# A change to a kernel

A Trainium2 kernel in raw Bass. Each change is traced through the code before it is run; then its result is given, and at the end why.

## The inputs

From the reference program:

~~~python
D_MODEL = 2048
BATCH = 1
SEQ = 256
DEPTH = 1
CHUNK = 64
EPS = 1e-6
N_MOD = 9
D_FF = 5632
SSD_D_INNER = 2048
SSD_HEAD_DIM = 64
SSD_HEADS = SSD_D_INNER // SSD_HEAD_DIM
SSD_GROUPS = 8
SSD_STATE = 128
SSD_CONV = 4
SSD_XBC = SSD_D_INNER + 2 * SSD_GROUPS * SSD_STATE
ATT_HEADS = 16
ATT_KV_HEADS = 4
ATT_HEAD_DIM = 128
ATT_WIDTH = ATT_HEADS * ATT_HEAD_DIM
ATT_KV_WIDTH = ATT_KV_HEADS * ATT_HEAD_DIM
IDX_HEADS = 16
IDX_HEAD_DIM = 64
TOPK_MAX = 256
Q_BLOCK = 128
ALIBI_MAX_BIAS = 8.0
N_BRANCH = 2
IN_SPLITS = (SSD_D_INNER, SSD_XBC, SSD_HEADS, ATT_WIDTH, ATT_KV_WIDTH, ATT_KV_WIDTH,
             IDX_HEADS * IDX_HEAD_DIM, IDX_HEAD_DIM, IDX_HEADS, N_BRANCH * D_MODEL)
D_IN_PROJ = sum(IN_SPLITS)
kernel_name = 'hybrid_ssd_dsa_macaron_block'
~~~

The reference program's inputs, by name, type and shape:

~~~text
x: float32 [1, 256, 2048]
c: float32 [1, 2048]
positions: int32 [1, 256]
w_ada: float32 [1, 2048, 18432]
b_ada: float32 [1, 18432]
norm_ffn1: float32 [1, 2048]
ffn1_w1: float32 [1, 2048, 5632]
ffn1_w3: float32 [1, 2048, 5632]
ffn1_w2: float32 [1, 5632, 2048]
norm_mix: float32 [1, 2048]
w_in: float32 [1, 2048, 14448]
ssd_conv_w: float32 [1, 4, 4096]
ssd_conv_b: float32 [1, 4096]
ssd_dt_bias: float32 [1, 32]
ssd_a_log: float32 [1, 32]
ssd_d: float32 [1, 32]
ssd_norm: float32 [1, 2048]
q_norm: float32 [1, 128]
k_norm: float32 [1, 128]
w_br_ssd: float32 [1, 2048, 2048]
w_br_att: float32 [1, 2048, 2048]
w_out: float32 [1, 2048, 2048]
norm_ffn2: float32 [1, 2048]
ffn2_w1: float32 [1, 2048, 5632]
ffn2_w3: float32 [1, 2048, 5632]
ffn2_w2: float32 [1, 5632, 2048]
~~~

## The kernel

This version passes the check below. Parts that the changes do not touch are left out, as marked.

~~~python
from contextlib import ExitStack
import numpy as np
import concourse.bass as bass
from concourse import mybir
F32 = mybir.dt.float32
F32R = mybir.dt.float32r
I32 = mybir.dt.int32
ALU = mybir.AluOpType
ACT = mybir.ActivationFunctionType
AX = mybir.AxisListType
P = 128
T = 256
HALF = T // P
# ... lines 14 to 20 left out
UPB = KT // 2
# ... lines 22 to 44 left out
SSD_H = 32
GROUPS = 8
# ... lines 47 to 80 left out
def build(nc, x, c, positions, w_ada, b_ada, norm_ffn1, ffn1_w1, ffn1_w3, ffn1_w2, norm_mix, w_in,
# ... lines 82 to 86 left out
    def place(name, offset, shape, dt=F32):
        return nc.alloc_sbuf_tensor_at(name, [P, *shape], dt, offset=origin + offset)
# ... lines 89 to 92 left out
    KB = 1024
# ... lines 94 to 109 left out
    upper = place("upper", region(P * 4), [P])
# ... lines 111 to 121 left out
    dt_bias = place("dt_bias", region(SSD_H * 4), [SSD_H])
    a_exp = place("a_exp", region(SSD_H * 4), [SSD_H])
    skip = place("skip", region(SSD_H * 4), [SSD_H])
    kiT = place("kiT", region(T * 4), [T])
    wi = place("wi", region(HALF * IDX_H * 4), [HALF, IDX_H])
    dt = place("dt", region(HALF * SSD_H * 4), [HALF, SSD_H])
    dta = place("dta", region(HALF * SSD_H * 4), [HALF, SSD_H])
    fold_s = place("fold_s", base[0], [6, ADA_COLS // FOLD])
    sp_v = place("sp_v", region(HALF * SSD_H * 4), [HALF, SSD_H])
    sp_e = place("sp_e", region(HALF * SSD_H * 4), [HALF, SSD_H])
    sp_s = place("sp_s", region(HALF * SSD_H * 4), [HALF, SSD_H])
    sp_p = place("sp_p", region(HALF * SSD_H * 4), [HALF, SSD_H])
    acum = place("acum", region(3 * SSD_H * 4), [3, SSD_H])
# ... lines 135 to 147 left out
    at_temp = (base[0] + 2 * P - 1) // (2 * P) * (2 * P)
# ... lines 149 to 156 left out
    aT2_lo = place("aT2_lo", at_temp + 60 * KB, [4, T], F32R)
    norm_tmp = place("norm_tmp", at_temp + 20 * KB, [2, 2, T])
    vecs = place("vecs", at_temp + 36 * KB, [P])
    c_row = place("c_row", at_temp + 39 * KB + 64, [P])
    convs = place("convs", at_temp + 36 * KB + 512, [P])
    badas = place("badas", at_temp + 37 * KB, [2, P])
    pos_row = place("pos_row", at_temp + 38 * KB, [T], I32)
    pos_col = place("pos_col", at_temp + 39 * KB, [HALF], I32)
    xs = place("xs", at_temp + 20 * KB, [GROUPS, HALF, T])
# ... lines 166 to 171 stand in the diff
    cT = place("cT", at_temp + 60 * KB, [GROUPS, T])
    qiT = place("qiT", at_temp + 68 * KB, [IDX_H // 2, T])
    oT_hi = place("oT_hi", at_temp + 52 * KB, [KT, T], F32R)
    oT_lo = place("oT_lo", at_temp + 68 * KB, [KT, T], F32R)
    PADW = T + 4
    padded = place("padded", at_y, [2, 4, PADW])
    conv = place("conv", at_y + 9 * KB, [4, T])
    decay = place("decay", at_y, [3, 4, P])
    cb = place("cb", at_y + 6 * KB, [3, P])
# ... lines 181 to 194 left out
    banned = place("banned", at_temp + 12 * KB, [HALF, T])
    rel = place("rel", at_temp + 14 * KB, [2, HALF, T])
    mT_hi = place("mT_hi", at_temp, [4, T], F32R)
    mT_lo = place("mT_lo", at_temp + 4 * KB, [4, T], F32R)
    gate_ffn = place("gate_ffn", at_temp + 44 * KB, [QB, NB])
    rstd_row = place("rstd_row", at_temp + 52 * KB, [T])
    gate_rows = place("gate_rows", at_temp + 53 * KB, [P])
    gate_mix = place("gate_mix", at_temp + 8 * KB, [QB, NB])
    gates = (gate_ffn, gate_mix, gate_ffn)
# ... lines 204 to 209 stand in the diff
        return ctx.enter_context(nc.semaphore(name))
    raw_in = [sem(f"raw_in{k}") for k in range(RAW)]
    hi_ready = sem("hi_ready")
    split_ready = sem("split_ready")
    unit_done = sem("unit_done")
    first_in = [sem(f"first_in{k}") for k in range(ADA_DEEP)]
    ada_in = [sem(f"ada_in{k}") for k in range(ADA_RING)]
    ada_used = sem("ada_used")
    ada_taken = sem("ada_taken")
# ... lines 219 to 271 left out
    xs_ready = sem("xs_ready")
    front_in = [sem("front_in0"), sem("front_in1")]
    front_copied = sem("front_copied")
    front_turned = sem("front_turned")
    front_read = sem("front_read")
    ki_turned = sem("ki_turned")
    kiT_ready = sem("kiT_ready")
    dt_step = sem("dt_step")
    dt_exp = sem("dt_exp")
    a_exp_ready = sem("a_exp_ready")
    dta_ready = sem("dta_ready")
# ... lines 283 to 288 stand in the diff
    y_raw = sem("y_raw")
    y_step = sem("y_step")
    y_gated = sem("y_gated")
    y_squares = sem("y_squares")
    y_rstd_ready = sem("y_rstd_ready")
    y_normed = sem("y_normed")
    y_turned = sem("y_turned")
    y_hi = sem("y_hi")
    y_lo = sem("y_lo")
    index_done = sem("index_done")
    rel_ready = sem("rel_ready")
# ... lines 300 to 306 left out
    head_ready = sem("head_ready")
# ... lines 308 to 329 left out
    FRONT = MIX + UPB
    FRONT_COLS = SSD_H + G0 - KI0
    FRONT_KT = KT // 2
    FRONT_UNITS = range(FRONT, FRONT + 2)
    FRONT_END = FRONT + 2
    start = [MIX] + [FRONT_END + UPB * b for b in range(NW - 1)]
    end = [s + UPB for s in start]
    M0 = end[-1]
    M1 = M0 + 4 * UPB
    MBODY = 5 * UPB
    MEND = M1 + (QB - 1) * MBODY
# ... lines 341 to 347 stand in the diff
    Y_ADDS = [0, (FBLK - 1 + QB) * QB]
    Y_MIX = (FBLK - 1) * QB
    ffn_w = [(ffn1_w1[0], ffn1_w3[0], ffn1_w2[0]), (ffn2_w1[0], ffn2_w3[0], ffn2_w2[0])]
    ffn_norm_col = [16, 48]
    FIRST = 3 * UPB
    FIRST_ORDER = [(w, j) for j in range(UPB) for w in range(3)]
    FIRST_BANK = (0, 2, 6)
    W1_DONE = FIRST - 2
    SET_TILES = ((0, 4), (4, 4), (8, 4), (12, 4))
# ... lines 357 to 476 left out
        before = landed + ((ffn2 - merge) // 2 if slot >= 2 else 0)
# ... lines 478 to 503 left out
    def mixed_ada(n):
        if n in FRONT_UNITS:
            return None
        i, w = divmod(n - MIX if n < FRONT else n - FRONT_END + UPB, 4 * UPB)
# ... lines 508 to 516 left out
    def _(sp):
        def load_unit(n, source):
            s = n.slot(RAW)
            if n.n0 >= RAW:
                sp.wait_ge(split_ready, n.count(plus=1 - RAW))
            sp.dma_start(as2(raw[:, s, :]), source).then_inc(raw_in[s], 16)
        def load_ada(m, source):
            slot, _, free = ada_slot(m)
            if free is not None:
                sp.wait_ge(ada_used, free)
            sp.dma_start(ada_row(slot), source).then_inc(ada_in[slot], 16)
        sp.dma_start(h[:], x[0].rearrange("(s p) d -> p s d", p=P)).then_inc(x_in, 16)
        for u in range(LATE[0]):
            if u < RAW:
                sp.wait_ge(ada_used, ada_own(FIRST_UNITS_AFTER[u]))
            load_unit(At(u), early_source(u))
        for f in range(2):
# ... lines 534 to 538 left out
            for u, source in enumerate(peeled):
# ... lines 540 to 542 left out
                if i is not None:
                    e, k = divmod(i, KT)
                    e += (ADA_FIRST, ADA_FFN2)[f]
                    if f and i == 0:
                        sp.wait_ge(unit_done, n)
                    load_ada(At(e * KT + k), ada_source(e, k))
            with sp.Fori(0, TRIPS[f]) as trip:
# ... lines 550 to 553 left out
                    if f == 0 and k is not None:
                        e = ADA_FIRST + ADA_PEELED[0]
                        load_ada(At(e * KT + k, ADA_TRIP * KT, trip), ada_source(trip * ADA_TRIP + (e + k // KT), k % KT))
            pair_of_blocks = ffn_sources(f, False, FBLK - 3) + closing_sources(f)
            for u, source in enumerate(pair_of_blocks):
                load_unit(At(n + PEELED[f] + TRIPS[f] * BODY + u), source)
                k = ada_unit_after("trip", u)
                if f == 0 and k is not None:
                    e = ADA_MIX - ADA_TRIP + k // KT
                    load_ada(At(e * KT + k % KT), ada_source(e, k % KT))
# ... lines 564 to 569 stand in the diff
                    dst = raw[:, s, 0:FRONT_KT * FRONT_COLS].rearrange("p (k n) -> p k n", k=FRONT_KT)
                    sp.wait_ge(split_ready, n + 1 - RAW)
                    sp.dma_start(dst[:, :, 0:SSD_H],
                                 w_in[0][rows, DT0:DT0 + SSD_H].rearrange("(k p) n -> p k n", p=P)).then_inc(front_in[n - FRONT], 16)
                    sp.dma_start(dst[:, :, SSD_H:],
                                 w_in[0][rows, KI0:G0].rearrange("(k p) n -> p k n", p=P)).then_inc(raw_in[s], 16)
                    continue
                load_unit(At(n), mix_source(n))
                if mixed_ada(n):
                    e, k = mixed_ada(n)
# ... lines 580 to 582 left out
            sp.wait_ge(logits_ready, HEADS)
            with sp.Fori(0, QB - 1) as trip:
# ... lines 585 to 591 left out
        for q in range(QB):
            cols = slice(q * NB, (q + 1) * NB)
            sp.wait_ge(h_ready, 2 * QB + q + 1)
            sp.dma_start(out[0].rearrange("(s p) d -> p s d", p=P)[:, :, cols], h[:, :, cols]).then_inc(stored, 16)
        sp.wait_ge(stored, 16 * QB)
    @block.gpsimd
    def _(pool):
        nc.gpsimd.memset(ident[:], 0.0).then_inc(consts, 1)
        nc.gpsimd.memset(upper[:], 1.0).then_inc(consts, 1)
# ... lines 601 to 605 left out
        nc.gpsimd.affine_select(out=upper[:], in_=upper[:], compare_op=ALU.is_ge, fill=0.0, base=0,
# ... lines 607 to 614 left out
        def inverse_root(dst, mid, src, size, signal):
            nc.gpsimd.tensor_scalar(mid, src, 1.0 / size, EPS, ALU.mult, ALU.add).then_inc(mean_ready, 1)
# ... lines 617 to 619 left out
        def norm(f):
# ... lines 621 to 625 left out
            rows = rstd_row[:].rearrange("p (o t) -> p o t", o=1).broadcast_to((P, 2, T))
# ... lines 627 to 631 left out
        def gate(k):
# ... lines 633 to 635 left out
            pool.dma_start(gates[k][:].rearrange("p q (r n) -> p (q r) n", n=P),
                           gate_dram[k:k + 1].broadcast_to((P, KT, P))).then_inc(gate_ready, 16)
# ... lines 638 to 660 left out
        for n in range(MIX, M1):
            for g in range(GROUPS):
                if n == ssd_start[g] + 9:
                    pool.wait_ge(y_squares, g + 1)
                    inverse_root(y_rstd[:], y_base[:], y_sum[:], T, y_rstd_ready)
            for i, b in enumerate([at_block["k"]] + [at_block["q"] + j for j in range(4)]):
                if n == end[b] + 3:
# ... lines 668 to 675 left out
    def _(act):
# ... lines 677 to 694 left out
        def cast(n):
# ... lines 696 to 702 left out
            nc.scalar.activation(w_hi[:, n.slot(SPLIT), 0:size], raw[:, n.slot(RAW), 0:size], ACT.Copy).then_inc(hi_ready, 1)
        def small_loads():
            def spread(dst, src):
                act.dma_start(dst, src.rearrange("(o n) -> o n", o=1).broadcast_to((P, src.shape[0]))).then_inc(pos_in, 16)
# ... lines 707 to 712 left out
        def a_exp_out():
            act.wait_ge(pos_in, 16 * 5)
            nc.scalar.activation(a_exp[:], a_exp[:], ACT.Exp).then_inc(a_exp_ready, 1)
# ... lines 716 to 721 left out
        def stage(f, j):
            act.wait_ge(xn_turned, UPB * f + j + 1)
            bank = turn_bank(f, j)
            if f == 0:
                ins = nc.scalar.activation(xT_raw[:, 2 * j:2 * j + 2, :], psum[:, bank, :].rearrange("p (k t) -> p k t", k=2), ACT.Copy)
            else:
                for k in range(2):
                    ins = nc.scalar.activation(xT_raw[:, 2 * j + k, :], psum[:, bank, k * T:(k + 1) * T], ACT.Copy,
                                               scale=scale_col[:, 2 * j + k:2 * j + k + 1])
            ins.then_inc(staged, 1)
        def norm_first():
# ... lines 733 to 736 left out
            for half in range(HALF):
                nc.scalar.activation(y[:, half, :], h[:, half, :], ACT.Copy, scale=rstd[:, half:half + 1]).then_inc(xn_ready, 1)
# ... lines 739 to 755 left out
        def gate_copy(k):
            act.wait_ge(gate_turned, k + 1)
            nc.scalar.activation(gate_rows[0:KT, :], psum[0:KT, GATE_BANK[k], 0:P], ACT.Copy).then_inc(gate_copied, 1)
        def norm(f):
            act.wait_ge(row_ready, f)
            nc.scalar.activation(rstd_row[:], psum[:, 4, 0:T], ACT.Copy).then_inc(row_copied, 1)
            for j in range(UPB):
                act.wait_ge(xm_ready, UPB * f + j + 1)
                for k in range(2):
                    col = mod_cols((0, 3, 6)[f]).start + 2 * j + k
                    ins = nc.scalar.activation(xT_hi[:, 2 * j + k, :], norm_tmp[:, j % 2, k, :], ACT.Identity,
                                               bias=modT[:, col:col + 1])
                ins.then_inc(xhi_ready, 1)
                cast_units((0, MIX, ffn_base[1])[f] + j + 2)
        def rows_of_set(e):
            act.wait_ge(scale_ready, e + 1)
            for j in (2 * e, 2 * e + 1):
                if j >= 2:
                    act.wait_ge(xlo_ready, j - 1)
                for k in range(2):
                    col = 2 * j + k
                    ins = nc.scalar.activation(norm_tmp[:, j % 2, k, :], xT_raw[:, col, :], ACT.Identity,
                                               scale=scale_col[:, col:col + 1], bias=modT[:, col:col + 1])
                ins.then_inc(xm_ready, 1)
                act.wait_ge(xm_ready, j + 1)
                nc.scalar.activation(xT_hi[:, 2 * j:2 * j + 2, :], norm_tmp[:, j % 2], ACT.Copy).then_inc(xhi_ready, 1)
        def keep(i):
            act.wait_ge(unit_done, KEPT_TO[i] + 1)
            nc.scalar.activation(kept(i), psum[:, 4:4 + HALF, :], ACT.Copy).then_inc(part_kept, 1)
# ... lines 785 to 788 left out
        def silu(o, bank=0):
            act.wait_ge(prod_ready, o.count()) if o.n0 else None
            nc.scalar.activation(silu_a[:], psum[:, bank:bank + HALF, :], ACT.Silu).then_inc(silu_ready, 1)
        def act_hi(o, bank=4, dst=aT_hi):
            act.wait_ge(act_turned, o.count(plus=1))
            nc.scalar.activation(dst[:], psum[:, bank:bank + 2, :].rearrange("p b (k t) -> p (b k) t", k=2),
                                 ACT.Copy).then_inc(ahi_ready, 1)
# ... lines 796 to 884 left out
        def conv_in(b):
            act.wait_ge(unit_done, end[b])
# ... lines 887 to 891 left out
            if b > at_block["xs"]:
                act.wait_ge(xs_turned, b - at_block["xs"])
            for j in range(2):
                src = psum[:, pair(b) + j, :].rearrange("p (k t) -> p k t", k=2)
                nc.scalar.activation(padded[:, b % 2, 2 * j:2 * j + 2, 3:3 + T], src, ACT.Copy)
            channel = {"xs": 0, "b": 16, "c": 24}[kind[b]] + 4 * WBLOCKS[b][1]
            for k in range(4):
                ins = nc.scalar.activation(conv[:, k, :], psum[:, pair(b) + k // 2, (k % 2) * T:(k % 2 + 1) * T],
                                           ACT.Identity, scale=convT[:, 96 + channel + k:97 + channel + k],
                                           bias=vecT[:, 80 + channel + k:81 + channel + k])
            ins.then_inc(pair_read[b % 2], 1)
        def conv_silu(b):
            act.wait_ge(taps, 12 * (b + 1))
            i = WBLOCKS[b][1]
            dst = {"xs": conv, "b": bT, "c": cT}[kind[b]]
            first = 0 if kind[b] == "xs" else 4 * i
            nc.scalar.activation(dst[:, first:first + 4, :], conv[:], ACT.Silu).then_inc(conv_out, 1)
        def by_group(bank):
            return psum[:, bank, :].rearrange("p (g n) -> p g n", g=2)
# ... lines 911 to 916 stand in the diff
        def z_out(b):
            i = WBLOCKS[b][1]
            act.wait_ge(unit_done, end[b])
            for half in range(HALF):
                ins = nc.scalar.activation(zs[:, 2 * i:2 * i + 2, half, :], by_group(pair(b) + half), ACT.Silu)
            ins.then_inc(pair_read[b % 2], 1)
        def front_copy():
            act.wait_ge(unit_done, FRONT_END)
            nc.scalar.activation(front_fm[0:FRONT_COLS, :], psum[0:FRONT_COLS, 5, 0:T], ACT.Copy).then_inc(front_copied, 1)
        def front_out():
            act.wait_ge(front_turned, 1)
            act.wait_ge(dt_step, 2)
            key_weight = psum[:, 4, 0:2 * FRONT_COLS].rearrange("p (s n) -> p s n", s=2)[:, :, SSD_H:]
            nc.scalar.activation(wi[:], key_weight[:, :, 64:80], ACT.Copy, scale=float((64 * IDX_H) ** -0.5))
            for e in range(2):
                ins = nc.scalar.activation(ki_tok[:, :, e, :], key_weight[:, :, 0:64], ACT.Copy)
            ins.then_inc(front_read, 1)
            nc.scalar.activation(sp_e[:], sp_e[:], ACT.Exp, scale=-1.0).then_inc(dt_exp, 1)
        def kiT_out():
            act.wait_ge(ki_turned, 1)
            nc.scalar.activation(kiT[:], psum[:, 5, 0:T], ACT.Copy).then_inc(kiT_ready, 1)
        def qi_out(b):
            i = WBLOCKS[b][1]
            act.wait_ge(unit_done, end[b])
            for j in range(2):
                ins = nc.scalar.activation(qiT[:, 4 * i + 2 * j:4 * i + 2 * j + 2, :],
                                           psum[:, pair(b) + j, :].rearrange("p (k t) -> p k t", k=2), ACT.Copy)
            ins.then_inc(pair_read[b % 2], 1)
        def v_out(b):
            act.wait_ge(unit_done, end[b])
            act.wait_ge(h_spilled, 16)
            for half in range(HALF):
                ins = nc.scalar.activation(vt[:, half, :], psum[:, pair(b) + half, :], ACT.Copy)
            ins.then_inc(pair_read[b % 2], 1)
        def head_squares(i, b):
            act.wait_ge(unit_done, end[b])
# ... lines 953 to 957 left out
        def k_out():
            act.wait_ge(head_turned, 1)
            act.wait_ge(h_spilled, 16)
            for j in range(2):
                ins = nc.scalar.activation(kT[:, 2 * j:2 * j + 2, :], psum[:, 5 + j, :].rearrange("p (k t) -> p k t", k=2),
                                           ACT.Copy, scale=vecT[:, 113:114])
            ins.then_inc(head_ready, 1)
        def q_out(i, j):
            act.wait_ge(head_turned, 1 + 2 * i + j + 1)
            act.wait_ge(q_scale_ready, 1)
            nc.scalar.activation(qT[:, 2 * j:2 * j + 2, :], psum[:, 7, :].rearrange("p (k t) -> p k t", k=2),
                                 ACT.Copy, scale=q_scale[:, 0:1]).then_inc(head_ready, 1)
        def index_relu(j):
            act.wait_ge(index_done, j + 1)
            if j:
                act.wait_ge(score_step, 4 * j)
# ... lines 974 to 982 stand in the diff
                ins = nc.scalar.activation(yg2[:, half, :], yg[:, half, :], ACT.Square, accum_out=y_sum[:, half:half + 1])
            ins.then_inc(y_squares, 1)
        def y_hi_out(g):
            act.wait_ge(y_turned, g + 1)
            for k in range(2):
                ins = nc.scalar.activation(yT_hi[:, 2 * g + k, :], psum[:, 4, k * T:(k + 1) * T], ACT.Copy,
                                           scale=vecT[:, 64 + 2 * g + k:65 + 2 * g + k])
            ins.then_inc(y_hi, 1)
        def probs_exp(a):
            act.wait_ge(logits_ready, a + 1)
            for half in range(HALF):
                ins = nc.scalar.activation(probs[:, a % 2, half, :], probs[:, a % 2, half, :], ACT.Exp,
                                           bias=row_max[:, a % 2, half:half + 1],
                                           accum_out=row_sum[:, a % 2, half:half + 1])
            ins.then_inc(exp_done, 1)
        def probs_out(a):
# ... lines 999 to 1001 left out
            nc.scalar.activation(pT[:, a % 2], psum[:, 6, :].rearrange("p (k t) -> p k t", k=2),
                                 ACT.Copy).then_inc(pT_ready, 1)
        def o_hi_out(a):
            act.wait_ge(o_done, a + 1)
            nc.scalar.activation(oT_hi[:, a, :], psum[:, 4, 0:T], ACT.Copy).then_inc(o_hi, 1)
# ... lines 1007 to 1014 left out
        def merged_hi(b):
            act.wait_ge(merged_turned, b.count(plus=1))
            for j in range(2):
                ins = nc.scalar.activation(mT_hi[:, 2 * j:2 * j + 2, :], psum[:, 4 + j, :].rearrange("p (k t) -> p k t", k=2), ACT.Copy)
            ins.then_inc(m_hi, 1)
        def mixer():
            for n in range(MIX, M1):
                cast_units(n + 1)
                for b in range(NW):
                    if kind[b] in ("b", "c", "xs"):
                        if n == end[b] + 2:
                            conv_in(b)
                        if n == end[b] + 6:
                            conv_silu(b)
                        if kind[b] == "xs" and n == end[b] + 9:
                            xs_out(b)
                    if n == end[b] + 2:
                        if kind[b] == "z":
                            z_out(b)
                        if kind[b] == "qi":
                            qi_out(b)
                        if kind[b] == "v":
                            v_out(b)
                        if kind[b] == "k":
# ... lines 1039 to 1045 stand in the diff
                if n == FRONT_END + 2:
                    front_copy()
                if n == FRONT_END + 6:
# ... lines 1049 to 1054 stand in the diff
                        decay_exp(g)
                    if n == s + 8:
                        y_square(g)
                    if n == s + 12:
                        y_hi_out(g)
                for j in range(8):
                    if n == index_slot[j] + 2:
                        index_relu(j)
                for a in range(HEADS):
                    if n == att_slot[a] + 3:
# ... lines 1065 to 1098 left out
    def _(dve):
# ... lines 1100 to 1109 left out
        def ada_add(m, k):
# ... lines 1111 to 1118 left out
            else:
                dve.wait_ge(ada_used, m.count())
                nc.vector.scalar_tensor_tensor(out=acc[:], in0=src, scalar=cact[:, k:k + 1], in1=acc[:],
                                               op0=ALU.mult, op1=ALU.add).then_inc(ada_used, 1)
        def ada_acc_of(e):
            return ada_acc[e.n0 % 2 if ADA_FIRST <= e.n0 < ADA_MIX else 0]
        def fold(e, which=range(ADA_COLS // FOLD_COLS)):
# ... lines 1126 to 1131 left out
            for c in which:
# ... lines 1133 to 1137 left out
                nc.vector.tensor_reduce(dst, fold_tmp[:].rearrange("p (b r) -> p b r", r=FOLD), AX.X, ALU.add).then_inc(fold_step, 1)
        def mods_out(i, bank):
# ... lines 1140 to 1142 left out
            nc.vector.tensor_tensor(modT[:, cols], psum[:, bank, 0:8 * (last - e)], badaT[:, cols],
                                    ALU.add).then_inc(mod_ready, last - e)
        def mod_first(e):
# ... lines 1146 to 1149 left out
            nc.vector.tensor_tensor(both(modT), psum[:, 4 + e % 2, 0:2 * count].rearrange("p (c k) -> p c k", c=2),
                                    both(badaT), ALU.add).then_inc(mod_ready, 1)
            dve.wait_ge(mod_ready, e + 1)
            part = slice(tile, tile + count)
            nc.vector.scalar_tensor_tensor(out=scale_col[:, part], in0=modT[:, mod_cols(1)][:, part], scalar=1.0,
                                           in1=vecT[:, KT:2 * KT][:, part], op0=ALU.add, op1=ALU.mult).then_inc(scale_ready, 1)
# ... lines 1156 to 1175 left out
        def sum_squares(f):
            dve.wait_ge(squares, QB * (f + 1))
            nc.vector.tensor_reduce(row_sums[:], ssum[:], AX.X, ALU.add).then_inc(sums_ready, 1)
        dve.wait_ge(cact_ready, 1)
        def ada_first(m):
# ... lines 1181 to 1191 left out
            for r in range(each):
# ... lines 1193 to 1195 left out
                else:
                    ins = nc.vector.scalar_tensor_tensor(out=acc[:, cols], in0=row[:, cols], scalar=cact[:, k + r:k + r + 1],
                                                         in1=acc[:, cols], op0=ALU.mult, op1=ALU.add)
# ... lines 1199 to 1217 left out
        def scale_out(f, mods):
            dve.wait_ge(mod_ready, mods)
            nc.vector.scalar_tensor_tensor(out=scale_col[:], in0=modT[:, mod_cols((1, 4, 7)[f])], scalar=1.0,
                                           in1=vecT[:, 16 * (f + 1):16 * (f + 1) + KT], op0=ALU.add,
                                           op1=ALU.mult).then_inc(scale_ready, 1)
        def lo(f, j):
# ... lines 1224 to 1228 left out
            else:
                for k in range(2):
                    col = 2 * j + k
                    ins = nc.vector.scalar_tensor_tensor(out=xT_lo[:, col, :], in0=norm_tmp[:, j % 2, k, :],
                                                         scalar=modT[:, shift + col:shift + col + 1], in1=xT_hi[:, col, :],
                                                         op0=ALU.add, op1=ALU.subtract)
# ... lines 1235 to 1264 left out
        def prod(o, n, bank=2):
# ... lines 1266 to 1270 left out
        def act_lo(o, bank=4, hi=aT_hi, lo=aT_lo):
# ... lines 1272 to 1274 left out
        def y_add(o, q, n, banks=(6, 4, 6, 4)):
# ... lines 1276 to 1282 left out
            nc.vector.tensor_tensor(y[:, :, cols], psum[:, bank:bank + HALF, :], y[:, :, cols], ALU.add).then_inc(y_added, 1)
        def add_kept(count):
# ... lines 1285 to 1289 left out
            nc.vector.tensor_tensor(kept(i), psum[:, bank:bank + HALF, :], kept(i), ALU.add).then_inc(part_added, 1)
# ... lines 1291 to 1404 left out
        def gate_of(f, q):
            return gates[2 * f][:, q:q + 1, :].broadcast_to((P, HALF, NB))
        def gate_step(f, q):
# ... lines 1408 to 1412 left out
            return nc.vector.tensor_tensor(h[:, :, cols], h[:, :, cols], y[:, :, cols], ALU.add)
# ... lines 1414 to 1424 left out
        def close_quarter(f, n, adds):
# ... lines 1426 to 1433 left out
            nc.vector.tensor_tensor(h[:, :, cols], h[:, :, cols], y[:, :, cols], ALU.add).then_inc(h_ready, 1)
        def finish(n, adds, k, factor):
            for q in range(QB):
                sub_units(n.n0 + min(2 * q + 4, UPB))
                cols = slice(q * NB, (q + 1) * NB)
                gate = gates[k][:, q:q + 1, :].broadcast_to((P, HALF, NB))
# ... lines 1440 to 1450 left out
                ins = nc.vector.tensor_tensor(h[:, :, cols], h[:, :, cols], y[:, :, cols], ALU.add)
# ... lines 1452 to 1461 left out
                nc.vector.tensor_tensor(h[:, :, cols], h[:, :, cols], y[:, :, cols], ALU.add).then_inc(h_ready, 1)
        def pair(b):
            return 2 * (b % 2)
        def conv_tap(b, j):
# ... lines 1466 to 1468 left out
            channel = {"xs": 0, "b": 16, "c": 24}[kind[b]] + 4 * WBLOCKS[b][1]
            for k in range(4):
                if j:
                    dve.wait_ge(taps, 12 * b + 4 * (j - 1) + k + 1)
                col = 32 * j + channel + k
                nc.vector.scalar_tensor_tensor(out=conv[:, k, :], in0=padded[:, b % 2, k, j:j + T],
                                               scalar=convT[:, col:col + 1], in1=conv[:, k, :],
                                               op0=ALU.mult, op1=ALU.add).then_inc(taps, 1)
# ... lines 1477 to 1481 left out
        def dt_first():
            dve.wait_ge(front_turned, 1)
            dt_do(nc.vector.tensor_tensor(sp_v[:], psum[:, 4, 0:2 * FRONT_COLS].rearrange("p (s n) -> p s n", s=2)[:, :, 0:SSD_H],
                                          dt_bias[:].rearrange("p (o n) -> p o n", o=1).broadcast_to((P, HALF, SSD_H)), ALU.add))
            dt_do(nc.vector.scalar_tensor_tensor(out=sp_e[:], in0=sp_v[:], scalar=-1.0, in1=sp_v[:], op0=ALU.mult, op1=ALU.max))
        def dt_rest(part):
            if part == 0:
                dve.wait_ge(dt_exp, 1)
                dt_do(nc.vector.tensor_scalar(sp_s[:], sp_e[:], 2.0, None, ALU.add))
# ... lines 1491 to 1494 left out
            for k in ((), (15, 13, 11), (9, 7, 5), (3,))[part]:
                dt_do(nc.vector.scalar_tensor_tensor(out=sp_p[:], in0=sp_p[:], scalar=1.0 / k, in1=sp_e[:],
                                                     op0=ALU.add, op1=ALU.mult))
            if part < 3:
                return
            dt_do(nc.vector.scalar_tensor_tensor(out=sp_p[:], in0=sp_p[:], scalar=1.0, in1=sp_s[:],
                                                 op0=ALU.add, op1=ALU.mult))
            dt_do(nc.vector.tensor_scalar(sp_v[:], sp_v[:], 0.0, None, ALU.max))
            dt_do(nc.vector.scalar_tensor_tensor(out=dt[:], in0=sp_p[:], scalar=2.0, in1=sp_v[:],
                                                 op0=ALU.mult, op1=ALU.add))
            dve.wait_ge(a_exp_ready, 1)
            nc.vector.scalar_tensor_tensor(out=dta[:], in0=dt[:], scalar=-1.0,
                                           in1=a_exp[:].rearrange("p (o n) -> p o n", o=1).broadcast_to((P, HALF, SSD_H)),
                                           op0=ALU.mult, op1=ALU.mult).then_inc(dta_ready, 1)
        def cum_out():
            dve.wait_ge(cum_ready, 1)
            dt_do(nc.vector.tensor_scalar(acum[:, 0:2, :], psum[:, 4, 0:64].rearrange("p (s n) -> p s n", s=2),
# ... lines 1512 to 1526 stand in the diff
        heads4 = lambda t: t.rearrange("p s (k d) -> p s k d", k=4)
        def per_head(t, g):
            return t[:, :, 4 * g:4 * g + 4].rearrange("p s (k o) -> p s k o", o=1).broadcast_to((P, HALF, 4, 64))
        def ssd_mask(g):
            dve.wait_ge(decay_ready, g + 1)
            dve.wait_ge(seg_ready, g + 1)
            dve.wait_ge(xs_ready, g // 2 + 1)
            nc.vector.tensor_tensor(xdt[:], heads4(xs[:, g]), per_head(dt, g), ALU.mult)
            for j in range(3):
                ins = nc.vector.tensor_tensor(decay[:, j], decay[:, j], cb[:, j:j + 1, :].broadcast_to((P, 4, P)), ALU.mult)
            ins.then_inc(masked_ready, 1)
        def ssd_gate(g):
            zb = at_block["z"] + g // 2
# ... lines 1540 to 1543 left out
            skips = skip[:, 4 * g:4 * g + 4].rearrange("p (o k q) -> p o k q", o=1, q=1).broadcast_to((P, HALF, 4, 64))
            nc.vector.tensor_tensor(heads4(yg[:]), heads4(xs[:, g]), skips, ALU.mult).then_inc(y_step, 1)
            dve.wait_ge(y_raw, g + 1)
            dve.wait_ge(y_step, 2 * g + 1)
            nc.vector.tensor_tensor(yg2[:], psum[:, 7, :].rearrange("p (s n) -> p s n", s=2), yg[:], ALU.add).then_inc(y_step, 1)
# ... lines 1549 to 1562 left out
        def head_sum(i):
            dve.wait_ge(sq_ready, i + 1)
            nc.vector.tensor_reduce(h_sum[:], sq[:].rearrange("p s (k d) -> p (s k) d", d=HD), AX.X, ALU.add).then_inc(head_sums, 1)
        def head_norm(i, b):
# ... lines 1567 to 1569 left out
            for half in range(HALF):
                r = h_rstd[:, 4 * half:4 * half + 4].rearrange("p (k o) -> p k o", o=1).broadcast_to((P, 4, HD))
# ... lines 1572 to 1574 left out
        def index_add(j):
            dve.wait_ge(rel_ready, j + 1)
            for e in range(2):
                for half in range(HALF):
# ... lines 1579 to 1582 left out
                    else:
                        dve.wait_ge(score_step, i - 1)
                        ins = nc.vector.scalar_tensor_tensor(out=score[:, half, :], in0=rel[:, e, half, :],
                                                             scalar=wi[:, half, head:head + 1], in1=score[:, half, :],
                                                             op0=ALU.mult, op1=ALU.add)
# ... lines 1588 to 1594 left out
        def admit():
# ... lines 1596 to 1606 left out
            for half in range(HALF):
                top_do(nc.vector.tensor_tensor(score[:, half, :], score[:, half, :], banned[:, half, :], ALU.add))
# ... lines 1609 to 1615 left out
        def top_out():
            top_wait()
            top_do(nc.vector.tensor_scalar(score[:], score[:], TAKEN, MASKED, ALU.not_equal, ALU.mult))
            top_do(nc.vector.scalar_tensor_tensor(out=dist[:], in0=banned[:], scalar=-1.0, in1=dist[:], op0=ALU.mult, op1=ALU.add))
            top_wait()
            nc.vector.tensor_tensor(dist[:], dist[:], score[:], ALU.add).then_inc(dist_ready, 1)
        def logits_out(a):
# ... lines 1623 to 1628 left out
            nc.vector.scalar_tensor_tensor(out=probs[:, a % 2], in0=dist[:], scalar=-slope,
                                           in1=psum[:, 5, :].rearrange("p (s t) -> p s t", s=2),
                                           op0=ALU.mult, op1=ALU.add).then_inc(logit_step, 1)
            dve.wait_ge(logit_step, a + 1)
            nc.vector.tensor_reduce(row_max[:, a % 2, :], probs[:, a % 2], AX.X, ALU.max, negate=True).then_inc(logits_ready, 1)
        def probs_norm(a):
# ... lines 1635 to 1637 left out
            nc.vector.tensor_tensor(probs[:, a % 2], probs[:, a % 2],
                                    row_inv[:, a % 2, :].rearrange("p (s o) -> p s o", o=1).broadcast_to((P, HALF, T)),
# ... lines 1640 to 1649 left out
        def merge_att(n, b):
# ... lines 1651 to 1657 left out
            nc.vector.tensor_tensor(sg0[:], sg0[:], sg1[:], ALU.add).then_inc(merged, 1)
# ... lines 1659 to 1664 left out
        def mixer():
            for n in range(MIX, M1):
                sub_units(n + 1)
                ada_mixed()
                for b in range(NW):
                    if kind[b] in ("b", "c", "xs") and n in (end[b] + 3, end[b] + 4, end[b] + 5):
                        conv_tap(b, n - end[b] - 3)
                    i = 0 if kind[b] == "k" else 1 + WBLOCKS[b][1]
                    if kind[b] in ("k", "q") and n == end[b] + 2:
                        head_sum(i)
                    if kind[b] in ("k", "q") and n == end[b] + 4:
                        head_norm(i, b)
                if n == FRONT_END + 5:
# ... lines 1678 to 1684 stand in the diff
                    if n == s + 2:
                        ssd_segments(g)
                    if n == s + 4:
                        ssd_mask(g)
                    if n == s + 7:
                        ssd_gate(g)
                    if n == s + 9:
                        ssd_norm_out(g)
                    if n == s + 12:
                        y_lo_out(g)
                for j in range(8):
                    if n == index_slot[j] + 3:
                        index_add(j)
                s = start[at_block["q"]]
# ... lines 1699 to 1748 left out
    def _(pe):
# ... lines 1750 to 1774 left out
        def turn_act(o, bank=4):
# ... lines 1776 to 1856 left out
        def turn_end(f, first):
# ... lines 1858 to 1863 left out
            for half in range(HALF):
                ins = nc.tensor.matmul(psum[:, 4, half * P:(half + 1) * P], rstd[:, half:half + 1].broadcast_to((P, P)),
# ... lines 1866 to 2033 left out
                w = slice(kk * FRONT_COLS, (kk + 1) * FRONT_COLS)
                nc.tensor.matmul(o, w_hi[:, s, w], xT_hi[:, k, :], start=k == 0, stop=False)
                nc.tensor.matmul(o, w_hi[:, s, w], xT_lo[:, k, :], start=False, stop=False)
                ins = nc.tensor.matmul(o, w_lo[:, s, w], xT_hi[:, k, :], start=False, stop=k == KT - 1)
            ins.then_inc(unit_done, 1)
        def turn_gate(chunk, bank):
            turn(psum[0:KT, bank, 0:P], modT[:, mod_cols(chunk)]).then_inc(gate_turned, 1)
        def plain(o, a, b, first=True, last=True):
            return nc.tensor.matmul(o, a, b, start=first, stop=last)
        def turn_xs(b):
            pe.wait_ge(conv_out, b + 1)
            i = WBLOCKS[b][1]
            if i:
                pe.wait_ge(xs_ready, i)
            for half in range(HALF):
                for k in range(4):
                    ins = turn(psum[:, 4 + half, k * P:(k + 1) * P], conv[:, k, half * P:(half + 1) * P])
            ins.then_inc(xs_turned, 1)
        def cumulate():
            pe.wait_ge(dta_ready, 1)
# ... lines 2054 to 2059 stand in the diff
                pe.wait_ge(xs_ready, 4)
            if g:
# ... lines 2062 to 2078 stand in the diff
                pe.wait_ge(y_gated, g)
            for k in range(4):
                plain(psum[:, 7, k * 64:(k + 1) * 64], decay[:, 0, k, :], xdt[:, 0, k, :])
                o = psum[:, 7, T + k * 64:T + (k + 1) * 64]
                plain(o, decay[:, 1, k, :], xdt[:, 0, k, :], True, False)
                ins = plain(o, decay[:, 2, k, :], xdt[:, 1, k, :], False, True)
            ins.then_inc(y_raw, 1)
        def turn_y(g):
            pe.wait_ge(y_normed, g + 1)
            pe.wait_ge(seg_ready, min(g + 2, GROUPS))
            for k in range(2):
                for half in range(HALF):
                    ins = turn(psum[:, 4, k * T + half * P:k * T + (half + 1) * P], yg2[:, half, k * P:(k + 1) * P])
            ins.then_inc(y_turned, 1)
        def index(j):
            if j == 0:
                qb = at_block["qi"] + 1
                pe.wait_ge(pair_read[(qb - 1) % 2], (qb - 1) // 2 + 1)
                pe.wait_ge(pair_read[qb % 2], qb // 2 + 1)
# ... lines 2098 to 2104 stand in the diff
                    ins = plain(psum[:, 5 + e, half * T:(half + 1) * T], qiT[rows, j, half * P:(half + 1) * P], kiT[rows, :])
            ins.then_inc(index_done, 1)
        def turn_heads(heads, bank):
            for i, k in enumerate(heads):
                for half in range(HALF):
                    ins = turn(psum[:, bank, i * T + half * P:i * T + (half + 1) * P], qn[:, half, k * HD:(k + 1) * HD])
            return ins
        def turn_k(b):
            pe.wait_ge(pair_read[b % 2], b // 2 + 1)
            pe.wait_ge(rel_ready, 8)
            turn_heads((0, 1), 5)
            turn_heads((2, 3), 6).then_inc(head_turned, 1)
        def turn_q(b, i, j):
            pe.wait_ge(pair_read[b % 2], b // 2 + 1)
            pe.wait_ge(y_gated, GROUPS)
            pe.wait_ge(head_ready, 1 + 2 * i + j)
            turn_heads((2 * j, 2 * j + 1), 7).then_inc(head_turned, 1)
        def logits(a):
            g, m = divmod(a, 4)
            pe.wait_ge(head_ready, 1 + 2 * g + m // 2 + 1)
            if a:
                pe.wait_ge(logits_ready, a)
            for half in range(HALF):
                ins = plain(psum[:, 5, half * T:(half + 1) * T], qT[:, m, half * P:(half + 1) * P], kT[:, g, :])
# ... lines 2129 to 2137 left out
        def attend(a):
            g = a // 4
            pe.wait_ge(pT_ready, a + 1)
            pe.wait_ge(o_lo, a) if a else pe.wait_ge(y_lo, GROUPS)
            if a == 0:
                vb = at_block["v"]
                pe.wait_ge(pair_read[vb % 2], vb // 2 + 1)
            for k in range(2):
                ins = plain(psum[:, 4, 0:T], vt[:, k, g * HD:(g + 1) * HD], pT[:, a % 2, k, :], k == 0, k == 1)
# ... lines 2147 to 2160 left out
                pe.wait_ge(y_added, (adds + (q - 1)).count())
            bank = 6 if q % 2 == 0 else 4
            for k in range(2):
                if tail:
                    turn_tail(2, 2 * q + k)
                unit(n + (2 * q + k), mT_hi, mT_lo, 2 * k, bank, k == 0, k == 1)
        def free_pair(which, count):
            pe.wait_ge(pair_read[which], count.count())
        def mixer():
            for n in range(MIX, M0):
# ... lines 2171 to 2177 stand in the diff
                if n == FRONT_END + 4:
                    pe.wait_ge(front_copied, 1)
                    for half in range(HALF):
                        ins = turn(psum[:, 4, half * FRONT_COLS:(half + 1) * FRONT_COLS],
                                   front_fm[0:FRONT_COLS, half * P:(half + 1) * P], FRONT_COLS)
                    ins.then_inc(front_turned, 1)
                if n == FRONT_END + 9:
                    pe.wait_ge(front_read, 1)
# ... lines 2186 to 2192 stand in the diff
                    front_unit(n)
                    continue
                b = max(i for i in range(NW) if start[i] <= n)
                u = n - start[b]
                if b >= 2 and u == 0:
                    pe.wait_ge(pair_read[b % 2], b // 2)
                if b == 0:
                    if u == 0:
                        pe.wait_ge(staged, UPB * 2)
                    pe.wait_ge(xlo_ready, UPB + u + 1)
                if kind[b] in ("b", "c", "xs", "qi"):
# ... lines 2204 to 2206 left out
            for n in range(M0, M1):
                b = NW - 1
                if n in (end[b] + 5, end[b] + 7):
                    turn_q(b, 3, (n - end[b] - 5) // 2)
# ... lines 2211 to 2237 left out
        def merge_unit(n, part, u, reads):
            if u == 0:
                free_pair(part % 2, reads)
                if part == 2:
                    pe.wait_ge(y_lo, GROUPS)
# ... lines 2243 to 2246 left out
        def side(n):
            for g in range(GROUPS):
                s = ssd_start[g]
# ... lines 2250 to 2255 left out
            for j in range(8):
                if n == index_slot[j]:
# ... lines 2258 to 2272 left out
def kernel(**inputs):
# ... lines 2274 to 2277 left out
    for name in _INS:
        a = np.ascontiguousarray(inputs[name])
        arrays[f"in_{name}"] = a
        args.append(nc.dram_tensor(f"in_{name}", a.shape, mybir.dt.from_np(a.dtype), kind="ExternalInput").ap())
    out = nc.dram_tensor("out", (1, T, D), F32, kind="ExternalOutput").ap()
# ... lines 2283 to 2285 left out
~~~

## The check

Each version is built for the chip and then run in the instruction-level simulator with its race detector on. The run must end, and the outputs must be finite and agree with the reference within bounds. A version can fail by a data race, a semaphore race, a deadlock, NaN or inf, wrong values, a read of memory that it has not written, or a refusal by the build. The simulator fills memory that was never written with NaN and refuses most reads of bytes that still belong to an earlier tile. The race detector takes semaphore waits and drains, with what follows from them, as order. Queue order serves between TensorE's matmuls and transposes, except in the row-tile case below; on another engine it does not order a compute instruction's write after an earlier compute instruction's read, whatever the distance. It also counts as data races, when nothing orders them, two engines on one PSUM bank and 32-partition quadrant, reads included; two matmuls from different row tiles of one tiling mode into one bank and quadrant; and two Pool instructions in which different Q7 cores both read or both write the same 16 partitions, the cores being counted from each operand's start partition. A wait on an engine's compute instruction covers its earlier compute instructions. Most reads of SBUF or PSUM bytes last written under another tensor's name are refused, padding included.

## Change 1, to the kernel above

~~~diff
--- before.py
+++ after.py
@@ -166,6 +166,8 @@
     front_fm = place("front_fm", at_temp + 21 * KB, [T])
     ki_tok = place("ki_tok", at_temp + 20 * KB, [HALF, 2, 64])
     zs = place("zs", at_temp + 36 * KB, [GROUPS, HALF, T])
+    cum_rows = place("cum_rows", at_temp + 22 * KB, [T])
+    cum_spread = place("cum_spread", at_temp + 76 * KB, [2, 4, T])
     yT_hi = place("yT_hi", at_temp + 20 * KB, [KT, T], F32R)
     yT_lo = place("yT_lo", at_temp + 36 * KB, [KT, T], F32R)
     bT = place("bT", at_temp + 52 * KB, [GROUPS, T])
@@ -204,6 +206,7 @@
     kept_far = place("kept_far", at_temp + 68 * KB, [4, HALF, NB])
     kept_near = place("kept_near", at_temp + 44 * KB, [2, HALF, NB])
     gate_dram = nc.dram_tensor("gate_rows", (3, KT, P), F32).ap()
+    cum_dram = nc.dram_tensor("cum_rows", (SSD_H, T), F32).ap()
     h_dram = nc.dram_tensor("h_spill", (P, HALF, D), F32).ap()
     psum = ctx.enter_context(nc.psum_tensor("psum", [P, 8, NB], F32))
     def sem(name):
@@ -283,6 +286,10 @@
     cum_ready = sem("cum_ready")
     acum_ready = sem("acum_ready")
     cb_ready = sem("cb_ready")
+    cum_copied = sem("cum_copied")
+    cum_stored = sem("cum_stored")
+    cum_in = [sem("cum_in0"), sem("cum_in1")]
+    off_ready = sem("off_ready")
     seg_ready = sem("seg_ready")
     decay_ready = sem("decay_ready")
     masked_ready = sem("masked_ready")
@@ -341,7 +348,8 @@
     kind = [w[0] for w in WBLOCKS]
     at_block = {k: kind.index(k) for k in ("b", "c", "xs", "z", "qi", "k", "v", "q")}
     ssd_start = [start[at_block["z"] + 1 + g] for g in range(GROUPS)]
-    index_slot = ([start[at_block["k"]] + 3 + j for j in range(4)] + [start[at_block["v"]] + 3 + j for j in range(4)])
+    index_slot = [start[at_block["k"]] + 1 + 2 * j for j in range(8)]
+    CUM_AT = FRONT_END + 2 * UPB
     att_start = [start[at_block["q"] + 2], start[at_block["q"] + 3], M0, M0 + UPB]
     att_slot = [att_start[a // 4] + 2 * (a % 4) for a in range(HEADS)]
     ffn_base = [0, MEND + UPB]
@@ -564,6 +572,15 @@
             if f == 1:
                 break
             for n in range(MIX, M0):
+                for g in range(GROUPS):
+                    if n == ssd_start[g] - 2:
+                        if g == 0:
+                            sp.wait_ge(cum_stored, 16)
+                        if g >= 2:
+                            sp.wait_ge(off_ready, g - 1)
+                            sp.wait_ge(seg_ready, g - 1)
+                        sp.dma_start(cum_spread[:, g % 2], cum_dram[4 * g:4 * g + 4, :].rearrange("(o r) n -> o r n", o=1)
+                                     .broadcast_to((P, 4, T))).then_inc(cum_in[g % 2], 16)
                 if n in FRONT_UNITS:
                     s = At(n).slot(RAW)
                     rows = slice((n - FRONT) * FRONT_KT * P, (n - FRONT + 1) * FRONT_KT * P)
@@ -911,6 +928,7 @@
         def xs_out(b):
             i = WBLOCKS[b][1]
             act.wait_ge(xs_turned, i + 1)
+            act.wait_ge(cum_stored, 16)
             for half in range(HALF):
                 ins = nc.scalar.activation(xs[:, 2 * i:2 * i + 2, half, :], by_group(4 + half), ACT.Copy)
             ins.then_inc(xs_ready, 1)
@@ -974,9 +992,25 @@
             for e in range(2):
                 ins = nc.scalar.activation(rel[:, e], psum[:, 5 + e, :].rearrange("p (s t) -> p s t", s=2), ACT.Relu)
             ins.then_inc(rel_ready, 1)
+        def cum_copy():
+            act.wait_ge(cum_ready, 1)
+            nc.scalar.activation(cum_rows[0:SSD_H, :], psum[0:SSD_H, 4, P:P + T], ACT.Copy).then_inc(cum_copied, 1)
+            act.wait_ge(cum_copied, 1)
+            act.dma_start(cum_dram, cum_rows[0:SSD_H, :]).then_inc(cum_stored, 16)
+        def decay_off(g):
+            act.wait_ge(cum_in[g % 2], 16 * (g // 2 + 1))
+            act.wait_ge(acum_ready, 1)
+            if g:
+                act.wait_ge(y_raw, g)
+                act.wait_ge(masked_ready, g)
+            for k in range(4):
+                ins = nc.scalar.activation(decay[:, 1, k, :], cum_spread[:, g % 2, k, P:T], ACT.Exp,
+                                           bias=acum[:, 2, 4 * g + k:4 * g + k + 1])
+            ins.then_inc(off_ready, 1)
         def decay_exp(g):
+            decay_off(g)
             act.wait_ge(seg_ready, g + 1)
-            nc.scalar.activation(decay[:], decay[:], ACT.Exp).then_inc(decay_ready, 1)
+            nc.scalar.activation(decay[:, 0:3:2], decay[:, 0:3:2], ACT.Exp).then_inc(decay_ready, 1)
         def y_square(g):
             act.wait_ge(y_gated, g + 1)
             for half in range(HALF):
@@ -1039,7 +1073,7 @@
                             head_squares(0, b)
                         if kind[b] == "q":
                             head_squares(1 + WBLOCKS[b][1], b)
-                    if kind[b] == "k" and n == end[b] + 9:
+                    if kind[b] == "k" and n == end[b] + 12:
                         k_out()
                     if kind[b] == "q" and n in (end[b] + 7, end[b] + 9):
                         q_out(WBLOCKS[b][1], (n - end[b] - 7) // 2)
@@ -1049,6 +1083,8 @@
                     front_out()
                 if n == FRONT_END + 11:
                     kiT_out()
+                if n == CUM_AT + 2:
+                    cum_copy()
                 for g in range(GROUPS):
                     s = ssd_start[g]
                     if n == s + 3:
@@ -1512,15 +1548,16 @@
                                           -1.0, None, ALU.mult))
             nc.vector.tensor_tensor(acum[:, 2, :], psum[:, 4, 64:96], acum[:, 0, :], ALU.add).then_inc(acum_ready, 1)
         def ssd_segments(g):
-            dve.wait_ge(cb_ready, g + 1)
+            dve.wait_ge(cum_in[g % 2], 16 * (g // 2 + 1))
             dve.wait_ge(acum_ready, 1)
             if g:
                 dve.wait_ge(y_raw, g)
                 dve.wait_ge(masked_ready, g)
-            for j, bank, col in ((0, 5, 0), (1, 6, 2), (2, 6, 1)):
+            for half in range(HALF):
                 for k in range(4):
-                    nc.vector.tensor_scalar(decay[:, j, k, :], psum[:, bank, k * P:(k + 1) * P],
-                                            acum[:, col, 4 * g + k:4 * g + k + 1], 0.0, ALU.add, ALU.min)
+                    nc.vector.tensor_scalar(decay[:, 2 * half, k, :], cum_spread[:, g % 2, k, half * P:(half + 1) * P],
+                                            acum[:, half, 4 * g + k:4 * g + k + 1], 0.0, ALU.add, ALU.min)
+            dve.wait_ge(cb_ready, g + 1)
             nc.vector.tensor_tensor(cb[:, 0, :], psum[:, 4, 0:P], upper[:], ALU.mult)
             nc.vector.tensor_copy(cb[:, 1, :], psum[:, 4, P:2 * P])
             nc.vector.tensor_tensor(cb[:, 2, :], psum[:, 4, 2 * P:3 * P], upper[:], ALU.mult).then_inc(seg_ready, 1)
@@ -1678,7 +1715,7 @@
                     dt_first()
                 if FRONT_END + 7 <= n < FRONT_END + 11:
                     dt_rest(n - FRONT_END - 7)
-                if n == FRONT_END + 2 * UPB + 2:
+                if n == CUM_AT + 2:
                     cum_out()
                 for g in range(GROUPS):
                     s = ssd_start[g]
@@ -2054,6 +2091,8 @@
             pe.wait_ge(front_read, 1)
             for half in range(HALF):
                 plain(psum[:, 4, half * SSD_H:(half + 1) * SSD_H], upper[:], dta[:, half, :])
+            for half in range(HALF):
+                plain(psum[0:SSD_H, 4, P + half * P:P + (half + 1) * P], dta[:, half, :], upper[:])
             plain(psum[:, 4, 64:96], ones[:], dta[:, 0, :]).then_inc(cum_ready, 1)
         def ssd_products(g):
             if g == 0:
@@ -2062,17 +2101,10 @@
                 pe.wait_ge(seg_ready, g)
             if g >= 2:
                 pe.wait_ge(y_lo, g - 1)
-            if g == 6:
-                pe.wait_ge(rel_ready, 4)
-            if g == 7:
-                pe.wait_ge(head_ready, 1)
+            if g == 0:
+                pe.wait_ge(cum_copied, 1)
             plain(psum[:, 4, 0:T], bT[:, g, 0:P], cT[:, g, :])
-            plain(psum[:, 4, T:T + P], bT[:, g, P:T], cT[:, g, P:T])
-            for half in range(HALF):
-                for k in range(4):
-                    ins = plain(psum[:, 5 + half, k * P:(k + 1) * P],
-                                dta[:, half, 4 * g + k:4 * g + k + 1].broadcast_to((P, P)), upper[:])
-            ins.then_inc(cb_ready, 1)
+            plain(psum[:, 4, T:T + P], bT[:, g, P:T], cT[:, g, P:T]).then_inc(cb_ready, 1)
         def ssd_y(g):
             pe.wait_ge(masked_ready, g + 1)
             if g:
@@ -2098,7 +2130,6 @@
                 pe.wait_ge(kiT_ready, 1)
             else:
                 pe.wait_ge(rel_ready, j)
-            pe.wait_ge(seg_ready, 6 if j < 4 else 7)
             for half in range(HALF):
                 for e in range(2):
                     rows = slice(64 * e, 64 * e + 64)
@@ -2171,7 +2202,7 @@
                 for b in range(NW):
                     if kind[b] == "xs" and n == end[b] + 7:
                         turn_xs(b)
-                    if kind[b] == "k" and n == end[b] + 7:
+                    if kind[b] == "k" and n == end[b] + 10:
                         turn_k(b)
                     if kind[b] == "q" and n in (end[b] + 5, end[b] + 7):
                         turn_q(b, WBLOCKS[b][1], (n - end[b] - 5) // 2)
@@ -2186,7 +2217,7 @@
                     for half in range(HALF):
                         ins = turn(psum[:, 5, half * P:(half + 1) * P], ki_tok[:, half].rearrange("p e n -> p (e n)"))
                     ins.then_inc(ki_turned, 1)
-                if n == FRONT_END + 2 * UPB:
+                if n == CUM_AT:
                     cumulate()
                 side(n)
                 if n in FRONT_UNITS:
~~~

### Trace

**1. The hunks, in order.**
- New SBUF names: `cum_rows` [T] at `at_temp + 22 KB`, and `cum_spread` [2, 4, T] at 76 KB.
- New DRAM tensor `cum_dram` (32, 256). New semaphores `cum_copied`, `cum_stored`, `cum_in[0..1]`, `off_ready`.
- `index_slot` becomes `start[k] + 1 + 2j`; `CUM_AT` names the old slot.
- SP: one broadcast load of `cum_spread[:, g % 2]` per group.
- `xs_out` gains a `cum_stored` wait.
- ScalarE: new `cum_copy` (reads bank 4) and `decay_off`; `decay_exp` covers only j = 0, 2.
- `k_out` moves to `end + 12`; `cum_copy` is placed at `CUM_AT + 2`.
- `ssd_segments` reads `cum_spread` instead of banks 5 and 6; its `cb_ready` wait moves down.
- `cum_out` slot renamed.
- `cumulate`: two new matmuls into bank 4, partitions 0 to 31.
- `ssd_products`: bank 5/6 matmuls and the `rel_ready` and `head_ready` waits go; a `cum_copied` wait is added.
- `index` loses its `seg_ready` wait; `turn_k` moves to `end + 10`; `cumulate` slot renamed.

**2. New matmuls in `cumulate`.** `plain(psum[0:SSD_H, 4, P + half * P:...], dta[:, half, :], upper[:])` has a stationary [128, 32] and a moving [128, 128] operand. The output is 32 partitions by 128 columns: columns 128 to 255, then 256 to 383. The old outputs occupy columns 0 to 95, so they are disjoint. All operands start at partition 0 with K = 128, so one row tile is used and queue order holds. Each matmul has start and stop set. The Trainium skill, "PSUM — Partial Sum Buffer", states that a first matmul clears written-bits and not data, so earlier results survive. The increment of `cum_ready` sits on the last matmul, which covers the new ones.

**3. Who reads bank 4 after `cum_ready`?**
- VectorE, `cum_out`: `dve.wait_ge(cum_ready, 1)`, then reads `psum[:, 4, 0:64]` and `psum[:, 4, 64:96]` on all 128 partitions. It ends with `then_inc(acum_ready, 1)`.
- ScalarE, `cum_copy`: `act.wait_ge(cum_ready, 1)`, then reads `psum[0:SSD_H, 4, P:P + T]`, partitions 0 to 31.

Both touch bank 4, quadrant 0. The columns differ, but the same skill page states that a ScalarE read against a VectorE read in one bank and quadrant collides even at disjoint columns. The check counts it as a data race.

**4. Does anything order those two reads?**
- Does `cum_copy` wait for VectorE? Its only wait before the activation is `cum_ready`. `acum_ready` appears on ScalarE only in `decay_off`, at `ssd_start[g] + 3`, many units later.
- Does `cum_out` wait for ScalarE? Its printed waits name `cum_ready`. `cum_copied` is waited on only by ScalarE itself and by TensorE in `ssd_products(0)`.
- Could the weight pipeline order them indirectly? Both are issued at n = `CUM_AT + 2`, after `cast_units(n + 1)` on ScalarE and `sub_units(n + 1)` on VectorE. The bodies of these helpers are left out.
- The placement bounds what they can give. A VectorE split of unit n could follow the cast of unit n, and that cast precedes `cum_copy` on ScalarE. A wait on it covers earlier ScalarE instructions only.
- In the other direction, the cast of unit n would need a VectorE instruction after `cum_out`, namely the split of unit n + 1 or later. A cast cannot depend on the split of a later unit.
- Other work in that trip: a `conv_tap` on VectorE may wait on `conv_in` of the same or an earlier n, which ScalarE issues before `cum_copy`. A `conv_silu` waits on `taps` from slots `end + 3` to `end + 5`, earlier than n, so before `cum_out`.

No chain runs from one read to the other. The pair is unordered on every schedule.

**5. Bytes of `cum_rows`.** It covers 22 to 23 KB, clear of `ki_tok` (20 to 21 KB) and `front_fm` (21 to 22 KB). It lies inside `norm_tmp` (20 to 24 KB) and `xs` (20 to 36 KB).
- VectorE's last `norm_tmp` read precedes `xlo_ready`, which TensorE waits on in block 0, before `cumulate`. `cum_copy` follows `cum_ready`.
- `xs_out` overwrites the bytes after `act.wait_ge(cum_stored, 16)`, which follows the store's read.
- The store is issued after `act.wait_ge(cum_copied, 1)` and reads only the 32 partitions written.

**6. `cum_spread` ring.** It covers 76 to 84 KB, after `qiT` (68 to 76 KB), and shares bytes with `oT_lo` (68 to 84 KB) and `kept_far`.
- g = 0 waits for `cum_stored` 16 and raises `cum_in0` to 16; readers wait for 16·1.
- g = 1 follows that wait on SP and raises `cum_in1` to 16.
- g = 2 waits for `off_ready` 1 and `seg_ready` 1, the two readers of group 0; `cum_in0` becomes 32, and 16·(2//2 + 1) = 32.
- g = 7 waits for both at 6, the readers of group 5; `cum_in1` becomes 64 = 16·4.

Each semaphore has one load in flight. `attend(0)` waits for `y_lo` 8, which comes after `ssd_segments(7)` and, through `decay_ready` 8, after `decay_off(7)`. The `oT_lo` writer is left out.

**7. `decay`.** ScalarE writes j = 1 and VectorE writes j = 0 and 2, which are disjoint. Both wait for `y_raw` g and `masked_ready` g. `ssd_mask` waits for `decay_ready`, raised by the instruction after the `decay_off` activations, which covers them. On values, j = 1 used to be min(cum of half 1 + `acum[:, 2]`, 0) followed by Exp. Now the same sum enters Exp as input plus bias without the clamp. With `dta` ≤ 0, the half-1 cumulative sum and the remaining half-0 sum are both ≤ 0 up to rounding. `cum_rows[h, half*128 + l]` equals the old broadcast product.

**8. Removed waits.** The `rel_ready`, `head_ready` and `seg_ready` waits guarded banks 5 and 6, which the scan no longer uses. For bank 4, `ssd_products(0)` now follows `cum_copied`. `turn_xs` for i = 0 also writes bank 4, after `conv_out` only. ScalarE raises that in `conv_silu`, after `cum_copy` whenever the xs blocks come after `CUM_AT`; the `cum_stored` wait in `xs_out` needs that placement to avoid a hang. `WBLOCKS` is left out.

**9. Moved slots.** With D = 2048, KT = 16 and UPB = 8, let S = `start[k]`. `index(7)` is at S + 15 and `index_relu(7)` at S + 17. `turn_k` is at S + 8 + 10 = S + 18 and waits for `rel_ready` 8, which is raised earlier. `k_out` at S + 20 follows it. The first `turn_q`, needing `head_ready` 1, comes later, since v and a q block follow k. Each `index(j)` at S + 1 + 2j precedes `index_relu(j − 1)` in slot terms by nothing: both fall at S + 1 + 2j, with TensorE waiting for `rel_ready` j, and the relu needs `index_done` j from two slots before and, for j ≥ 2, `score_step` 4(j − 1) from `index_add(j − 2)` one slot before. That forms no cycle.

**10. Weighing.** The bank 4, quadrant 0 reads by `cum_copy` on ScalarE and `cum_out` on VectorE are released by the same `cum_ready` increment with no order between them. This is certain on every schedule and falls at `CUM_AT + 2`, ahead of the ring, decay and index changes. The points resting on omitted lines come later. The run is expected to stop on a PSUM bank conflict, reported as a data race.

Verdict before the run: it fails with a data race (chance of passing: 5 in 100).

### Result

The version failed with a data race.

~~~text
PsumBankConflict: PSUM bank conflict (core 0): DVE READ(psum) and the earlier Activation READ(psum) both use PSUM bank 4, partitions 0-31, and nothing orders them: the earlier instruction is Activation instruction #452 and engine DVE is only synchronized with Activation instructions through #445.
Prior Instruction I-4195 : ACT Activation wait:S[cum_ready]>=1 out=[dt.float32@cum_rows_122_set:[[256, 32], [1, 256]]] in=[dt.float32@psum_set+2176:[[4096, 32], [1, 256]], 0, 1, 0] func=ActivationFunctionType.Copy  update:S[cum_copied]++1
Current Instruction I-7886 : DVE TensorScalarPtr wait:S[cum_ready]>=1 out=[dt.float32@acum_87_set:[[96, 128], [1, 64]]] in=[dt.float32@psum_set+2048:[[4096, 128], [1, 64]], -1] op0=AluOpType.mult reverse0=False op1=AluOpType.bypass reverse1=False apply_transpose=False is_tensor_scalar_addr=False is_scalar_tensor_tensor=False is_tensor_tensor_scan=False negate_second_output=False  update:S[dt_step]++1
~~~

## Trying a fix

Steps 3 and 4 found this fault: Activation I-4195 (#452, `cum_copy`) and DVE I-7886 (`cum_out`) read bank 4, partitions 0-31, while DVE knows Activation only through #445. The repair can order them; a `cum_copied` wait in `cum_out` covers both its reads.

~~~diff
--- before.py
+++ after.py
@@ -1545,4 +1545,5 @@
         def cum_out():
             dve.wait_ge(cum_ready, 1)
+            dve.wait_ge(cum_copied, 1)
             dt_do(nc.vector.tensor_scalar(acum[:, 0:2, :], psum[:, 4, 0:64].rearrange("p (s n) -> p s n", s=2),
                                           -1.0, None, ALU.mult))
~~~

`cum_copied` rises once, after the ScalarE read, and `cum_copy` needs only `cum_ready` from TensorE, so the new wait closes the pair without a visible cycle. The hidden risks are the moved index slots: `index_add(7)` falls at S + 18 instead of S + 17, and the slots of `admit` are left out. Earlier users of the `cum_spread` bytes are also partly unseen. A pass is somewhat more likely than not. Chance of passing: 72 in 100.

The patched version passed the check.

The run confirms that the added `cum_copied` wait in `cum_out` closes the reported pair and that nothing else in the check fails; it was not run on a chip. The patch cures the fault: the wait puts both VectorE reads after the ScalarE read and keeps all of the change. It gives up running `cum_out` beside `cum_copy`. Giving the new products a bank of their own, with their own guards, was another place to mend. The risks that the forecast drew from left-out lines did not show.

## Why change 1 failed

The rule comes from the check and from the Trainium skill, "PSUM — Partial Sum Buffer": two engines may not access one bank and quadrant unordered, even as two reads of disjoint columns. Before the change, `cum_out` was likely the only reader released by `cum_ready`.

A chip would be harmed: that page reports `PSUM_COLLISION` and wrong read data when such reads overlap (not run here).

The trace in hindsight. Steps 3 and 4 decided it, and both hold. Step 4 rested partly on the left-out bodies of `cast_units` and `sub_units`; the message settles that doubt for the reported pair. Step 8 rested on the unprinted `WBLOCKS` for the order of the first `turn_xs` after `cum_copy`. The failing run stopped before testing it; the patched version adds no wait there and passes, so the existing order serves. Step 6 left the `oT_lo` writer open, also on unprinted lines, and the pass shows no fault there. The trace named no second fault, and none showed.

To carry over. When a change adds a PSUM output to an existing matmul group and gives it a reader on a second engine, check whether both readers share a bank and 32-partition quadrant, and whether a chain of waits puts one after the other. Waits of both on the producer's semaphore give no such order, and disjoint columns and read-only access do not make the pair safe.
